# A change to a kernel

A Trainium2 kernel in raw Bass. Each change is traced through the code before it is run; then its result is given, and at the end why.

## The inputs

From the reference program:

~~~python
D_MODEL = 1024
BATCH = 1
SEQ = 512
DEPTH = 2
N_MIXERS = 2
N_RET_LAYERS = (DEPTH + 1) // 2
N_CONV_LAYERS = DEPTH // 2
RET_HEADS = 4
RET_DK = 256
RET_DV = 512
RET_QK = RET_HEADS * RET_DK
RET_V = RET_HEADS * RET_DV
RET_IN = 2 * RET_QK + 2 * RET_V
RET_CHUNK = 128
ROPE_BASE = 10000.0
CONV_WIDTH = 31
MOE_GROUPS = 4
MOE_EXPERTS_PER_GROUP = 8
MOE_EXPERTS = MOE_GROUPS * MOE_EXPERTS_PER_GROUP
MOE_TOPK = 2
MOE_FF = 512
MOE_BLOCK = 128
NORM_EPS = 1e-6
kernel_name = "hybrid_retention_conformer_hmoe"
_drawn_inputs = setup_inputs
def setup_inputs(seed: int = 0) -> dict:
    key = jax.random.key(seed)
    ks = iter(jax.random.split(key, 32))
    D = D_MODEL
    f32 = jnp.float32
    def nrm(shape, scale):
        return jax.random.normal(next(ks), shape, f32) * scale
    x = jax.random.normal(next(ks), (BATCH, SEQ, D), f32)
    offs = jax.random.randint(next(ks), (BATCH, 1), 0, 1024, dtype=jnp.int32)
    positions = (jnp.arange(SEQ, dtype=jnp.int32)[None, :] + offs).astype(jnp.int32)
    return {
        "x": x,
        "positions": positions,
        "norm_mix_g": 1.0 + nrm((DEPTH, D), 0.01),
        "norm_ffn_g": 1.0 + nrm((DEPTH, D), 0.01),
        "ret_w_in": nrm((N_RET_LAYERS, D, RET_IN), D ** -0.5),
        "ret_head_g": 1.0 + nrm((N_RET_LAYERS, RET_V), 0.01),
        "ret_w_out": nrm((N_RET_LAYERS, RET_V, D), RET_V ** -0.5),
        "conv_w_pw1": nrm((N_CONV_LAYERS, D, 2 * D), D ** -0.5),
        "conv_b_pw1": nrm((N_CONV_LAYERS, 2 * D), 0.01),
        "conv_w_dw": nrm((N_CONV_LAYERS, CONV_WIDTH, D), CONV_WIDTH ** -0.5),
        "conv_b_dw": nrm((N_CONV_LAYERS, D), 0.01),
        "conv_ln_g": 1.0 + nrm((N_CONV_LAYERS, D), 0.01),
        "conv_ln_b": nrm((N_CONV_LAYERS, D), 0.01),
        "conv_w_pw2": nrm((N_CONV_LAYERS, D, D), D ** -0.5),
        "conv_b_pw2": nrm((N_CONV_LAYERS, D), 0.01),
        "moe_w_rg": nrm((DEPTH, D, MOE_GROUPS), D ** -0.5),
        "moe_b_rg": nrm((DEPTH, MOE_GROUPS), 0.01),
        "moe_w_re": nrm((DEPTH, D, MOE_EXPERTS), D ** -0.5),
        "moe_b_re": nrm((DEPTH, MOE_EXPERTS), 0.01),
        "moe_w_gate": nrm((DEPTH, MOE_EXPERTS, D, MOE_FF), D ** -0.5),
        "moe_w_up": nrm((DEPTH, MOE_EXPERTS, D, MOE_FF), D ** -0.5),
        "moe_w_down": nrm((DEPTH, MOE_EXPERTS, MOE_FF, D), MOE_FF ** -0.5),
        "final_norm_g": 1.0 + nrm((D,), 0.01),
    }
def setup_inputs(seed=0):
    import zlib
    import numpy as np
    out = dict(_drawn_inputs(seed))
    spreads = {}
    factors = {'ret_head_g': 12.794,
     'conv_b_pw1': 3.908,
     'conv_b_dw': 3.539,
     'conv_ln_g': 33.315,
     'conv_ln_b': 32.31,
     'conv_b_pw2': 21.432,
     'moe_b_rg': 15.118,
     'final_norm_g': 32.057,
     'norm_ffn_g': 5.572,
     'moe_b_re': 4.593}
    for name, (base, spread) in spreads.items():
        noise = np.random.default_rng([zlib.crc32(name.encode()), seed]).standard_normal(out[name].shape)
        drawn = base * np.exp(spread * noise) if base else spread * noise
        out[name] = jnp.asarray(drawn.astype(out[name].dtype))
    for name, factor in factors.items():
        out[name] = (out[name] * factor).astype(out[name].dtype)
    return out
~~~

## The kernel

This version passes the check below. Parts that the changes do not touch are left out, as marked.

~~~python
from contextlib import ExitStack
import numpy as np
import concourse.bass as bass
from concourse import mybir
ALU = mybir.AluOpType
ACT = mybir.ActivationFunctionType
F32 = mybir.dt.float32
F32R = mybir.dt.float32r
I32 = mybir.dt.int32
U32 = mybir.dt.uint32
AX = mybir.AxisListType.X
P = 128
S = 512
D = 1024
NT = S // P
KT = D // P
HEADS, DK, DV = 4, 256, 512
QK, RV = HEADS * DK, HEADS * DV
WIDTH = 31
PAD = WIDTH - 1
NG, NPG = 4, 8
NE = NG * NPG
FF = 512
NL = 2
EPS = 1e-6
BLK = 32
QW = D // 4
GRP = 8
NBLK = 72
BIG = 1.0e6
FAR = 1.0e30
SLOT = 4096
NSLOT = 6
NWT = 4
TILES = 8
C_ID, C_TRI, C_ONE, C_IOTA, C_MOD = 0, 128, 256, 384, 456
C_INV, C_QOFF, C_REV4, C_REV32, C_A, C_TOK = 584, 585, 586, 590, 622, 630
NCONST = 638
G_MIX, G_FFN, G_HEAD, B_PW1, B_DW, LN_G, LN_B, W_DW = 0, 16, 32, 48, 64, 72, 80, 88
NPAR = W_DW + KT * WIDTH
SPARE = (NE - 3, NE - 2, NE - 1)
PE_CHANNELS = (2, 3)
DVE_CHANNELS = (0, 1, 4, 5, 6, 7)
SHARED, SHARED_TAPS = 7, 10
TWO_PI = 6.283185307179586
PI = 3.1415925
ROUND = 12582912.0
TURN = (6.28125, 0.0019350051879882812, 3.0199159819567e-07)
class Link:
    def __init__(self, eng, sem):
        self.eng, self.sem, self.n = eng, sem, 0
    def sent(self, ins):
        ins.then_inc(self.sem, 1)
        self.n = self.n + 1
    def wait(self):
        self.eng.wait_ge(self.sem, self.n)
    def done(self, ins):
        self.sent(ins)
        self.wait()
def program(nc, x_in, pos_in, const_in, decay_in, par_in, w_in, w_out, w_pw1, w_pw2, b_pw2,
            w_router, b_router, w_gate, w_up, w_down, g_final, out):
    with ExitStack() as ctx:
        def sb(name, shape, dt=F32):
            return ctx.enter_context(nc.sbuf_tensor(name, shape, dt))
        def sem(name):
            return ctx.enter_context(nc.semaphore(name))
        def sems(name, n):
            return [sem(f"{name}{i}") for i in range(n)]
        def next_tensor():
            return -(-nc.sbuf_base // 32) * 32
        ps = ctx.enter_context(nc.psum_tensor("ps", [P, 8, 512], F32))
# ... lines 72 to 75 left out
        hT = sb("hT", [P, KT, S])
        area_a_at = next_tensor()
        area_a = sb("area_a", [P, 4096])
        area_b = sb("area_b", [P, KT * (S + PAD)])
        area_c_at = next_tensor()
        area_c = sb("area_c", [P, 6144])
        trig = sb("trig", [P, 2, S])
        const = sb("const", [P, NCONST])
        par = sb("par", [P, NPAR])
        wr = sb("wr", [P, NL, KT, NG + NE])
        bias_2 = sb("bias_2", [1, D])
        bias_r = sb("bias_r", [P, NL, NG + NE])
        small = sb("small", [P, 64])
        cum = sb("cum", [P, NE + 2], I32)
        idx = sb("idx", [P, 2, NBLK], I32)
        idx_g = sb("idx_g", [P, GRP], I32)
        idx_s = sb("idx_s", [P, GRP], I32)
# ... lines 93 to 97 left out
        aT_e = sb("aT_e", [P, P])
        def over(name, shape, under, words):
            return nc.alloc_sbuf_tensor_at(name, shape, F32R, offset=under + 4 * words)
        hT_hi = over("hT_hi", [P, KT, S], hT_at, 0)
        w_hi = over("w_hi", [P, NWT, 512], ring_at, 4 * SLOT)
        w_lo = over("w_lo", [P, NWT, 512], ring_at, 4 * SLOT + NWT * 512)
        hT_lo = over("hT_lo", [P, KT, S], ring_at, 5 * SLOT)
        oT_hi = over("oT_hi", [P, NT, S], area_a_at, 2048)
        oT_lo = over("oT_lo", [P, NT, S], area_c_at, 2048)
        ident = const[:, C_ID:C_ID + P]
        tri = const[:, C_TRI:C_TRI + P]
        ones = const[:, C_ONE:C_ONE + P]
        eps = small[:, 0:1]
        ss = small[:, 4:8]
# ... lines 112 to 122 left out
        qT = area_c[:, 0:1024].rearrange("p (d s) -> p d s", d=2)
        kT = area_c[:, 1024:2048].rearrange("p (d s) -> p d s", d=2)
        tmp = area_c[:, 2048:4096].rearrange("p (d s) -> p d s", d=4)
        decay = area_c[:, 4096:6144].rearrange("p (h s) -> p h s", h=HEADS)
        z = area_c[:, 0:4096].rearrange("p (c s) -> p c s", c=KT)
        sig = area_c[:, 4096:5120].rearrange("p (b s) -> p b s", b=2)
        ln_root, ln_scale = sig[:, 0, :], sig[:, 1, :]
# ... lines 130 to 132 left out
        logits = area_b[:, 0:144].rearrange("p (i e) -> p i e", i=NT)
        le = area_b[:, 144:272].rearrange("p (i e) -> p i e", i=NT)
        eq = area_b[:, 272:400].rearrange("p (i e) -> p i e", i=NT)
        onehot = area_b[:, 400:656]
        before = area_b[:, 656:944]
        work = area_b[:, 944:1200].rearrange("p (j e) -> p j e", j=8)
        group_hot = area_b[:, 1200:1216].rearrange("p (i g) -> p i g", i=NT)
        pick, best, second, gate = (area_b[:, 1216 + 4 * n:1220 + 4 * n] for n in range(4))
        rank, base = area_b[:, 1232:1240], area_b[:, 1240:1248]
        ranki, blki = area_b[:, 1248:1256].bitcast(I32), area_b[:, 1256:1264].bitcast(I32)
        count, blocks, upto = area_b[:, 1264:1296].bitcast(I32), area_b[:, 1296:1328], area_b[:, 1328:1360]
        logitsT = area_b[0:NG + NE, 1408:1408 + S]
        spare = [hT[:, :, :].rearrange("p k s -> p (k s)"), area_c[:, 0:SLOT], area_b[:, 0:SLOT]]
        gfin = trig[:, :, :].rearrange("p a s -> p (a s)")
        slot_hot = area_c[:, 0:1024].rearrange("p (j s) -> p j s", j=8)
        block_hot = area_c[:, 1024:1024 + 16 * NBLK].rearrange("p (j b) -> p j b", j=8)
        hg_in = area_a[:, 0:GRP * QW].rearrange("p (b c) -> p b c", b=GRP)
        y_out = area_c[:, 4096:4096 + GRP * QW].rearrange("p (b c) -> p b c", b=GRP)
        xn_dram = [nc.dram_tensor(f"xn_dram{l}", [4 * S, QW], F32, kind="Internal").ap() for l in range(NL)]
        y_dram = [nc.dram_tensor(f"y_dram{l}", [8 * S, QW], F32, kind="Internal").ap() for l in range(NL)]
        slot_loaded = sems("slot_loaded", NSLOT)
        x_loaded = sems("x_loaded", NT)
        const_loaded = sem("const_loaded")
        decay_loaded = sem("decay_loaded")
        par_loaded = sem("par_loaded")
        pos_loaded = sem("pos_loaded")
# ... lines 159 to 165 left out
        pool_link = sem("pool_link")
# ... lines 167 to 171 left out
        hi_ready, lo_ready, tile_used = sem("hi_ready"), sem("lo_ready"), sem("tile_used")
        hThi_ready, hTlo_ready, oTlo_ready = sem("hThi_ready"), sem("hTlo_ready"), sem("oTlo_ready")
        combined = sem("combined")
        trig_arg = sem("trig_arg")
        trig_ready = sem("trig_ready")
        sc_mm, pv_mm, tr_mm = (sem(n) for n in ("sc_mm", "pv_mm", "tr_mm"))
        rot_ready, sT_ready, on_ready, x_added = (
# ... lines 179 to 188 left out
        def both(name):
            return sems(name, NL)
        wts_ready, rstd_ready, logitT_ready, logitT_mm, logit_mm, exp_arg, exp_ready, onehot_ready, rank_mm, cum_ready, spread_ready, idx_mm, idx_ready = (
            both(n) for n in ("wts_ready", "rstd_ready", "logitT_ready", "logitT_mm", "logit_mm", "exp_arg", "exp_ready", "onehot_ready", "rank_mm", "cum_ready",
                              "spread_ready", "idx_mm", "idx_ready"))
        gathered = [sems(f"gathered{l}_", GRP) for l in range(NL)]
# ... lines 195 to 201 left out
        def expert_base(l, s):
            early = sum(slots_of[e % 2][2] == s for e in SPARE)
            return after_ret[s] + l * (16 * (NE // 2 - early) + in_conv[s])
# ... lines 205 to 210 left out
        def tile_column(output, k):
            return (k % 4) * D + (k // 4) * 512 if output else k * 512
        block = ctx.enter_context(nc.Block())
        @block.sync
        def _(sp):
            def load_columns(s, w, k, lo, n, at=0):
                dst = ring[:, s, :].rearrange("p (k c) -> p k c", k=k)[:, :, at:at + n]
                sp.dma_start(dst, w[:, bass.ds(lo, n)].rearrange("(k p) c -> p k c", p=P)) \
                    .then_inc(slot_loaded[s], 16)
            def load_rows(s, w, lo, n):
                k = n // P
                dst = ring[:, s, :].rearrange("p (k c) -> p k c", k=k)
                sp.dma_start(dst, w[bass.ds(lo, n), :].rearrange("(k p) c -> p k c", p=P)) \
                    .then_inc(slot_loaded[s], 16)
            def load_head_qk(h):
                load_columns(0, w_in, KT, h * DK, DK)
                load_columns(0, w_in, KT, h * DK + QK, DK, at=DK)
            for i in range(NT):
                sp.dma_start(x[:, i, :], x_in[i * P:(i + 1) * P, :]).then_inc(x_loaded[i], 16)
            load_head_qk(0)
            load_columns(1, w_in, KT, 2 * QK, DV)
# ... lines 232 to 243 left out
            def first_experts(l, tiles):
                sources = [(w_gate, 0, D), (w_up, 0, D), (w_down, 0, FF), (w_gate, 1, D), (w_up, 1, D), (w_down, 1, FF)]
                for s, (w, e, n) in enumerate(sources):
                    if s < 4:
                        sp.wait_ge(lo_ready, tiles[s])
                    elif s == 4:
                        sp.wait_ge(tile_used, NWT + tiles[4])
                    load_rows(s, w[l, e], 0, n)
# ... lines 252 to 321 left out
        def _(pool):
            def split_lo(n, place, s, at):
                pool.wait_ge(hi_ready, n + 1)
                nc.gpsimd.tensor_tensor(w_lo[:, place, :], ring[:, s, at:at + 512],
                                        w_hi[:, place, :].bitcast(F32), ALU.subtract).then_inc(lo_ready, 1)
            with pool.Fori(0, HEADS) as h:
                for s in range(4):
                    for k in range(TILES):
                        split_lo(4 * TILES * h + (s * TILES + k), k % NWT, s, tile_column(s == 3, k))
            gather_bound, scatter_bound = pool.to_reg(4 * S - 1), pool.to_reg(8 * S - 1)
            for l in range(NL):
                def gather(b):
                    pool.indirect_dma_start(
                        hg_in[:, b, :], None, xn_dram[l],
                        bass.IndirectOffsetOnAxis(ap=idx_g[:, b:b + 1].bitcast(U32), axis=0),
                        bounds_check=gather_bound, oob_is_err=False).then_inc(gathered[l][b], 16)
                def scatter(b):
                    pool.indirect_dma_start(
                        y_dram[l], bass.IndirectOffsetOnAxis(ap=idx_s[:, b:b + 1].bitcast(U32), axis=0),
                        y_out[:, b, :], None, bounds_check=scatter_bound, oob_is_err=False) \
                        .then_inc((scattered_lo if b < GRP // 2 else scattered_hi)[l], 16)
                if l == 1:
                    for n in range(pw1_tiles + 2 * TILES):
# ... lines 345 to 349 left out
                pool.sem_inc(y_free[l], GRP)
                for b in range(GRP):
                    gather(b)
                    if b >= GRP // 2:
                        pool.wait_ge(gathered[l][b - GRP // 2], 16)
                        pool.sem_inc(rows_in[l], 1)
                total = pool.value_load(cum[0:1, NE:NE + 1], min_val=NE, max_val=NBLK - GRP)
                steps = pool.value_load(cum[0:1, NE + 1:NE + 2], min_val=NE // GRP - 1, max_val=NBLK // GRP - 2)
                for b in range(GRP):
                    pool.wait_ge(gathered[l][b], 16)
                with pool.Fori(0, steps) as g:
                    pool.tensor_copy(idx_g[:, :], idx[:, 1, bass.ds(GRP * g + GRP, GRP)]).then_inc(idx_copied[l], 1)
                    pool.tensor_copy(idx_s[:, :], idx[:, 0, bass.ds(GRP * g, GRP)]).then_inc(idx_copied[l], 1)
                    pool.wait_ge(idx_copied[l], 2 * g + 3)
                    for b in range(GRP):
                        ahead = (b + GRP // 2) % GRP
                        pool.wait_ge(gathered[l][ahead], 16 * g + (16 if ahead > b else 32))
                        pool.sem_inc(rows_in[l], 1)
                        pool.wait_ge(staged[l], GRP * g + (b + 1))
# ... lines 369 to 392 left out
        def _(act):
            link = Link(act, act_link)
            def norm_roots(n, x_ready):
                for i in range(NT):
                    x_ready(i)
                    link.done(nc.scalar.activation(xn[:, i, :], x[:, i, :], ACT.Square, accum_out=ss[:, i:i + 1]))
                    nc.scalar.activation(rt[:, i:i + 1], ss[:, i:i + 1], ACT.Sqrt, bias=eps,
                                         scale=1.0 / D).then_inc(root_ready, 1)
            def split_hi(n, place, s, at):
                act.wait_ge(tile_used, n + 1)
                nc.scalar.copy(w_hi[:, place, :], ring[:, s, at:at + 512]).then_inc(hi_ready, 1)
            def norm_hi(n, m, gain):
                for k in range(KT):
                    act.wait_ge(hT_mm, KT * n + k + 1)
                    nc.scalar.activation(hT_hi[:, k, :], ps[:, k, :], ACT.Copy,
                                         scale=par[:, gain + k:gain + k + 1]).then_inc(hThi_ready, 1)
            def turned_x(n):
                for k in range(0, KT, 2):
                    act.wait_ge(hT_mm, KT * n + k + 1)
                    nc.scalar.copy(hT[:, k, :], ps[:, k, :]).then_inc(hT_even, 1)
            def expert_norm(l):
                act.wait_ge(rstd_ready[l], 1)
                for i in range(NT):
                    nc.scalar.activation(xn[:, i, :], x[:, i, :], ACT.Copy, scale=rstd[:, i:i + 1]) \
                        .then_inc(xn_ready, 1)
# ... lines 418 to 432 left out
                        .then_inc(y_ready[l], 1)
                act.wait_ge(y_ready[l], total)
                act.sem_inc(y_ready[l], GRP)
            act.dma_start(const[:, :], const_in).then_inc(const_loaded, 16)
            act.dma_start(par[:, :], par_in).then_inc(par_loaded, 16)
            act.dma_start(area_b[:, 0:S].bitcast(I32), pos_in.partition_broadcast(P)).then_inc(pos_loaded, 16)
            act.dma_start(wr[:, :, :, :], w_router).then_inc(par_loaded, 16)
            act.dma_start(bias_2[:, :], b_pw2).then_inc(par_loaded, 16)
            act.dma_start(bias_r[:, :, :].rearrange("p l e -> p (l e)"), b_router.partition_broadcast(P)) \
                .then_inc(par_loaded, 16)
            act.wait_ge(pad_zero, 1)
            norm_roots(0, lambda i: act.wait_ge(x_loaded[i], 16))
            act.wait_ge(par_loaded, 64)
            norm_hi(0, 0, G_MIX)
            act.wait_ge(trig_arg, 1)
            nc.scalar.activation(trig[:, :, :], trig[:, :, :], ACT.Sin).then_inc(trig_ready, 1)
            with act.Fori(0, HEADS) as h:
                def split(s, first, last):
                    for k in range(first, last):
                        split_hi(4 * TILES * h + (s * TILES + k), k % NWT, s, tile_column(s == 3, k))
# ... lines 453 to 485 left out
            def split_conv(first, last):
                for n in range(first, last):
                    if n % TILES == 0:
                        s = n // TILES % 4
                        act.wait_ge(slot_loaded[s], expert_base(1, s) - in_conv[s] + (32 if n < pw1_tiles else 48))
                    split_hi(ret_tiles + n, n % NWT, n // TILES % 4, tile_column(False, n % TILES))
# ... lines 492 to 530 left out
        def _(pe):
            def turn_norm(n):
                for k in range(KT):
                    for i in range(NT):
                        if k == 0:
                            pe.wait_ge(xn_ready, 4 * n + i + 1)
                        last = nc.tensor.transpose(ps[:, k, i * P:(i + 1) * P], xn[:, i, k * P:(k + 1) * P], ident)
                    last.then_inc(hT_mm, 1)
            def turn_x(added, count):
                for k in range(KT):
                    for i in range(NT):
                        if k == 0:
                            pe.wait_ge(added, count - NT)
                        elif k == KT // 2:
                            pe.wait_ge(added, count - NT + i + 1)
                        last = nc.tensor.transpose(ps[:, k, i * P:(i + 1) * P], x[:, i, k * P:(k + 1) * P], ident)
                    last.then_inc(hT_mm, 1)
            def three(at, lhs, rhs, start, stop):
                nc.tensor.matmul(at, lhs[0], rhs[0], start=start, stop=False)
                nc.tensor.matmul(at, lhs[0], rhs[1], start=False, stop=False)
                return nc.tensor.matmul(at, lhs[1], rhs[0], start=False, stop=stop)
            def product(number, bank, weights_stand, operand=None, last=True, tiles=range(TILES), split=None):
                tokens = operand or (hT_hi, hT_lo)
                for k in tiles:
# ... lines 555 to 560 left out
                    for m in range(4):
# ... lines 562 to 566 left out
                        else:
                            ins = three(ps[:, bank + m, :], [t[:, row, cols] for t in tokens], w, start, stop)
                    ins.then_inc(tile_used, 1)
            def route(l):
                for k in range(KT):
                    pe.wait_ge(hT_odd if k % 2 else hT_even, 4 * l + k // 2 + 1)
                    last = nc.tensor.matmul(ps[0:NG + NE, 0, :], wr[:, l, k, :], hT[:, k, :],
                                            start=(k == 0), stop=(k == KT - 1))
                last.then_inc(logitT_mm[l], 1)
                pe.wait_ge(logitT_ready[l], 1)
                for i in range(NT):
                    last = nc.tensor.transpose(ps[:, 1, i * 64:i * 64 + NG + NE], logitsT[:, i * P:(i + 1) * P],
                                               ident[0:NG + NE, 0:NG + NE])
                last.then_inc(logit_mm[l], 1)
                pe.wait_ge(onehot_ready[l], 1)
                nc.tensor.matmul(ps[:, 5, 0:8 * NE], tri, onehot[:, :], start=True, stop=False)
                nc.tensor.matmul(ps[:, 5, 0:8 * NE], ones, before[:, 0:8 * NE], start=False, stop=True)
                nc.tensor.matmul(ps[:, 6, 0:NE], ones, before[:, 8 * NE:9 * NE], start=True, stop=True) \
                    .then_inc(rank_mm[l], 1)
                pe.wait_ge(spread_ready[l], 1)
                for j in range(8):
                    last = nc.tensor.matmul(ps[:, 7, 0:2 * NBLK], slot_hot[:, j, :], block_hot[:, j, :],
                                            start=(j == 0), stop=(j == 7))
                last.then_inc(idx_mm[l], 1)
            def turn_block(l, t):
                pe.wait_ge(staged[l], t + 1)
                for c in range(2):
                    last = nc.tensor.transpose(ps[:, 1, c * P:(c + 1) * P], hg[:, c * P:(c + 1) * P], ident)
                last.then_inc(t1_mm[l], 1)
            def one_block(l, t, pair, s_gate, s_up, s_down, early=None):
                gate_up = ring[:, s_gate:s_gate + 2, :].rearrange("p w (k f) -> p w k f", k=KT)
                down = (ring[:, s_down, :] if early is None else spare[early]).rearrange("p (k d) -> p k d", k=4)
# ... lines 599 to 639 left out
                def tile(s):
                    return lambda k: 4 * TILES * h + (s * TILES + k)
# ... lines 642 to 706 left out
        def _(dve):
            link = Link(dve, dve_link)
            V = nc.vector
            def scale_norm(n, tiles=range(NT)):
                for i in tiles:
                    dve.wait_ge(root_ready, 4 * n + i + 1)
                    link.done(V.reciprocal(rstd[:, i:i + 1], rt[:, i:i + 1]))
                    if n < 4:
                        V.tensor_scalar(xn[:, i, :], x[:, i, :], rstd[:, i:i + 1], None, ALU.mult) \
                            .then_inc(xn_ready, 1)
                    else:
                        V.scalar_tensor_tensor(out=xn[:, i, :], in0=x[:, i, :], scalar=rstd[:, i:i + 1],
                                               in1=gfin[:, :], op0=ALU.mult, op1=ALU.mult).then_inc(xn_ready, 1)
            def turned_x(n):
                for k in range(1, KT, 2):
                    dve.wait_ge(hT_mm, KT * n + k + 1)
                    V.tensor_copy(hT[:, k, :], ps[:, k, :]).then_inc(hT_odd, 1)
            def expert_norm(l, n):
                dve.wait_ge(root_ready, 4 * n + NT)
                V.reciprocal(rstd[:, :], rt[:, :]).then_inc(rstd_ready[l], 1)
            def norm_lo(n, m, gain):
                for k in range(KT):
                    dve.wait_ge(hThi_ready, KT * m + k + 1)
                    V.scalar_tensor_tensor(out=hT_lo[:, k, :], in0=ps[:, k, :], scalar=par[:, gain + k:gain + k + 1],
                                           in1=hT_hi[:, k, :].bitcast(F32), op0=ALU.mult, op1=ALU.subtract) \
                        .then_inc(hTlo_ready, 1)
            def first_max(l, scores, best, rev, n, oh):
                shape = [P, NT, n]
                link.done(V.tensor_tensor(eq[:, :, 0:n], scores, best.unsqueeze(2).to_broadcast(shape), ALU.is_equal))
                link.done(V.tensor_tensor(eq[:, :, 0:n], eq[:, :, 0:n], rev.unsqueeze(1).to_broadcast(shape), ALU.mult))
                link.done(V.tensor_reduce(pick[:, :], eq[:, :, 0:n], AX, ALU.max))
                link.done(V.tensor_tensor(oh, eq[:, :, 0:n], pick[:, :].unsqueeze(2).to_broadcast(shape), ALU.is_equal))
            def route(l):
                dve.wait_ge(logitT_mm[l], 1)
                V.tensor_copy(logitsT, ps[0:NG + NE, 0, :]).then_inc(logitT_ready[l], 1)
                dve.wait_ge(logit_mm[l], 1)
                dve.wait_ge(rstd_ready[l], 1)
                for i in range(NT):
                    link.sent(V.scalar_tensor_tensor(out=logits[:, i, :], in0=ps[:, 1, i * 64:i * 64 + NG + NE],
                                                     scalar=rstd[:, i:i + 1], in1=bias_r[:, l, :],
                                                     op0=ALU.mult, op1=ALU.add))
                link.wait()
                lg = logits[:, :, 0:NG]
                link.done(V.tensor_reduce(best[:, :], lg, AX, ALU.max))
# ... lines 751 to 755 left out
                for i in range(NT):
                    link.sent(V.tensor_tensor(
                        le[:, i, :].rearrange("p (g e) -> p g e", g=NG),
                        logits[:, i, NG:NG + NE].rearrange("p (g e) -> p g e", g=NG),
                        group_hot[:, i, :].unsqueeze(2).to_broadcast([P, NG, NPG]), ALU.add))
                link.wait()
                rev = const[:, C_REV32:C_REV32 + NE]
                oh = onehot[:, :].rearrange("p (j e) -> p j e", j=8)
                link.done(V.tensor_reduce(best[:, :], le[:, :, :], AX, ALU.max))
                first_max(l, le[:, :, :], best[:, :], rev, NE, oh[:, 0:NT, :])
                link.done(V.scalar_tensor_tensor(out=le[:, :, :], in0=oh[:, 0:NT, :], scalar=-3.0 * FAR,
                                                 in1=le[:, :, :], op0=ALU.mult, op1=ALU.add))
                link.done(V.tensor_reduce(second[:, :], le[:, :, :], AX, ALU.max))
                V.tensor_tensor(expert_exp, second[:, :], best[:, :], ALU.subtract).then_inc(exp_arg[l], 1)
                first_max(l, le[:, :, :], second[:, :], rev, NE, oh[:, NT:2 * NT, :])
                link.done(V.memset(before[:, 0:NE], 0.0))
                for j in range(8):
                    ins = V.tensor_tensor(before[:, (j + 1) * NE:(j + 2) * NE], before[:, j * NE:(j + 1) * NE],
                                          onehot[:, j * NE:(j + 1) * NE], ALU.add)
                    if j < 7:
                        link.done(ins)
                ins.then_inc(onehot_ready[l], 1)
                dve.wait_ge(rank_mm[l], 1)
                link.done(V.tensor_scalar(count[:, :], ps[:, 6, 0:NE], BLK - 1.0, None, ALU.add))
                link.done(V.tensor_single_scalar(count[:, :], count[:, :], 5, ALU.arith_shift_right))
                link.done(V.tensor_scalar(blocks[:, :], count[:, :], 1.0, None, ALU.max))
                link.done(V.tensor_tensor_scan(upto[:, :], blocks[:, :], blocks[:, :], 0.0, ALU.add, ALU.bypass))
# ... lines 783 to 794 left out
                link.done(V.tensor_single_scalar(ranki[:, :], ranki[:, :], BLK - 1, ALU.bitwise_and))
                link.done(V.tensor_copy(rank[:, :], ranki[:, :]))
                link.done(V.tensor_tensor(base[:, :], base[:, :], blki[:, :], ALU.add))
                link.sent(V.tensor_tensor(slot_hot[:, :, :],
                                          const[:, C_MOD:C_MOD + P].unsqueeze(1).to_broadcast([P, 8, P]),
                                          rank[:, :].unsqueeze(2).to_broadcast([P, 8, P]), ALU.is_equal))
                link.done(V.tensor_tensor(block_hot[:, :, 0:NBLK],
                                          const[:, C_IOTA:C_IOTA + NBLK].unsqueeze(1).to_broadcast([P, 8, NBLK]),
                                          base[:, :].unsqueeze(2).to_broadcast([P, 8, NBLK]), ALU.is_equal))
                link.done(V.tensor_tensor(block_hot[:, :, NBLK:2 * NBLK], block_hot[:, :, 0:NBLK],
                                          const[:, C_TOK:C_TOK + 8].unsqueeze(2).to_broadcast([P, 8, NBLK]), ALU.mult))
                V.tensor_tensor(block_hot[:, :, 0:NBLK], block_hot[:, :, 0:NBLK],
                                const[:, C_A:C_A + 8].unsqueeze(2).to_broadcast([P, 8, NBLK]), ALU.mult) \
                    .then_inc(spread_ready[l], 1)
                dve.wait_ge(idx_mm[l], 1)
                dve.wait_ge(spread_ready[l], 1)
                table = before[:, 0:2 * NBLK]
                link.done(V.tensor_scalar(table, ps[:, 7, 0:2 * NBLK], 0.0, BIG, ALU.is_equal, ALU.mult))
                link.done(V.tensor_tensor(table, table, ps[:, 7, 0:2 * NBLK], ALU.add))
                V.tensor_scalar(idx[:, :, :], table.rearrange("p (a b) -> p a b", a=2), 4.0, const[:, C_QOFF:C_QOFF + 1],
                                ALU.mult, ALU.add).then_inc(idx_ready[l], 1)
                dve.wait_ge(exp_ready[l], 2)
                link.done(V.tensor_reduce(gate[:, :], group_exp.rearrange("p (i g) -> p i g", i=NT), AX, ALU.add))
# ... lines 818 to 822 left out
            def turned_block(l, t, gain):
                for c in range(2):
                    ins = V.tensor_tensor(
                        hgT[:, :, :].rearrange("p (q c) s -> p c q s", c=2)[:, c],
                        ps[:, 1, c * P:(c + 1) * P].rearrange("p (q s) -> p q s", q=4),
                        par[:, gain:gain + KT].rearrange("p (q c) -> p c q", c=2)[:, c].unsqueeze(2)
                        .to_broadcast([P, 4, BLK]), ALU.mult)
                ins.then_inc(hgT_ready[l], 1)
            def stage(l, t):
                dve.wait_ge(rows_in[l], t + 1)
                V.tensor_copy(hg[:, :], area_a[:, bass.ds((t % GRP) * QW, QW)]).then_inc(staged[l], 1)
# ... lines 834 to 849 left out
            def combine(l, n):
                dve.wait_ge(wts_ready[l], 1)
                for i in range(NT):
                    dve.wait_ge(y_loaded[l][i], 16)
                    for k in range(2):
# ... lines 855 to 857 left out
                        if k == 0:
                            link.done(ins)
                    ins.then_inc(combined, 1)
                    if i > 0:
                        scale_norm(n, [i - 1])
                scale_norm(n, [NT - 1])
            V.memset(small[:, 0:4], EPS).then_inc(pad_zero, 1)
            link.done(V.memset(cum[:, 0:1], 0))
            dve.wait_ge(const_loaded, 16)
            dve.wait_ge(pos_loaded, 16)
            ang, turns, low, wrap = (tmp[:, n, :] for n in range(4))
            sin, cos = trig[:, 0, :], trig[:, 1, :]
            link.done(V.tensor_copy(ang, area_b[:, 0:S].bitcast(I32)))
            link.done(V.tensor_scalar(ang, ang, const[:, C_INV:C_INV + 1], None, ALU.mult))
            link.done(V.tensor_scalar(turns, ang, 1.0 / TWO_PI, ROUND, ALU.mult, ALU.add))
            link.done(V.tensor_scalar(turns, turns, ROUND, None, ALU.subtract))
            for part in TURN:
                link.done(V.scalar_tensor_tensor(out=ang, in0=turns, scalar=-part, in1=ang, op0=ALU.mult, op1=ALU.add))
            link.done(V.tensor_scalar(low, ang, TWO_PI / 4, None, ALU.add))
            link.done(V.tensor_scalar(wrap, low, PI, -TWO_PI, ALU.is_gt, ALU.mult))
            link.done(V.tensor_tensor(low, low, wrap, ALU.add))
            link.done(V.tensor_scalar(sin, ang, PI, -PI, ALU.min, ALU.max))
            V.tensor_scalar(cos, low, PI, -PI, ALU.min, ALU.max).then_inc(trig_arg, 1)
            scale_norm(0)
            dve.wait_ge(par_loaded, 64)
            norm_lo(0, 0, G_MIX)
            V.sem_inc(x_added, 8)
            for l in range(NL):
                gains = par[:, G_FFN + KT * l:G_FFN + KT * (l + 1)].unsqueeze(2).to_broadcast([P, KT, NG + NE])
                link.done(V.tensor_tensor(wr[:, l], wr[:, l], gains, ALU.mult))
            dve.wait_ge(trig_ready, 1)
            dve.wait_ge(decay_loaded, 16)
            with dve.Fori(0, HEADS) as h:
                for n, dst in enumerate((qT, kT)):
# ... lines 892 to 898 left out
                    V.tensor_tensor(tmp[:, 2, :], lo, sin, ALU.mult)
                    V.tensor_tensor(tmp[:, 3, :], hi, cos, ALU.mult).then_inc(dve_head, 1)
                    dve.wait_ge(dve_head, 2 * h + (n + 1))
                    V.tensor_tensor(dst[:, 0, :], tmp[:, 0, :], tmp[:, 1, :], ALU.subtract).then_inc(rot_ready, 1)
# ... lines 903 to 935 left out
            def glu(j):
                for c in (2 * j, 2 * j + 1):
                    dve.wait_ge(sig_ready, c + 1)
                    V.scalar_tensor_tensor(out=uT[:, c, PAD:PAD + S], in0=ps[:, 4 * (j % 2) + c % 2, :],
                                           scalar=par[:, B_PW1 + c:B_PW1 + c + 1], in1=sig[:, c % 2, :],
                                           op0=ALU.add, op1=ALU.mult).then_inc(u_ready, 1)
# ... lines 942 to 980 left out
            def scale_z(k):
                V.tensor_tensor(z[:, k, :], z[:, k, :], ln_scale, ALU.mult).then_inc(zn_ready, 1)
# ... lines 983 to 1001 left out
_NAMES = ("x_in", "pos_in", "const_in", "decay_in", "par_in", "w_in", "w_out", "w_pw1", "w_pw2", "b_pw2",
# ... lines 1003 to 1024 left out
def kernel(**inputs):
# ... lines 1026 to 1028 left out
    const, decay = shape_constants()
    def columns(w):
        return w.reshape(-1, P).T
# ... lines 1032 to 1046 left out
    aps = [nc.dram_tensor(n, arrays[n].shape, mybir.dt.from_np(arrays[n].dtype), kind="ExternalInput").ap()
           for n in _NAMES]
    out = nc.dram_tensor("out", (S, D), F32, kind="ExternalOutput").ap()
# ... lines 1050 to 1053 left out
~~~

## The check

Each version is built for the chip and then run in the instruction-level simulator with its race detector on. The run must end, and the outputs must be finite and agree with the reference within bounds. A version can fail by a data race, a semaphore race, a deadlock, NaN or inf, wrong values, a read of memory that it has not written, or a refusal by the build. The simulator fills memory that was never written with NaN and refuses most reads of bytes that still belong to an earlier tile.

## Change 1, to the kernel above

~~~diff
--- before.py
+++ after.py
@@ -76,6 +76,7 @@
         hT = sb("hT", [P, KT, S])
         area_a_at = next_tensor()
         area_a = sb("area_a", [P, 4096])
+        area_b_at = next_tensor()
         area_b = sb("area_b", [P, KT * (S + PAD)])
         area_c_at = next_tensor()
         area_c = sb("area_c", [P, 6144])
@@ -86,6 +87,7 @@
         bias_2 = sb("bias_2", [1, D])
         bias_r = sb("bias_r", [P, NL, NG + NE])
         small = sb("small", [P, 64])
+        counting = sb("counting", [P, 2, P], F32R)
         cum = sb("cum", [P, NE + 2], I32)
         idx = sb("idx", [P, 2, NBLK], I32)
         idx_g = sb("idx_g", [P, GRP], I32)
@@ -104,8 +106,10 @@
         hT_lo = over("hT_lo", [P, KT, S], ring_at, 5 * SLOT)
         oT_hi = over("oT_hi", [P, NT, S], area_a_at, 2048)
         oT_lo = over("oT_lo", [P, NT, S], area_c_at, 2048)
+        onehot_r = over("onehot_r", [P, (NT * 2 + 1) * NE], area_b_at, 400)
+        slot_hot_r = over("slot_hot_r", [P, 8, P], area_c_at, 0)
+        block_hot_r = over("block_hot_r", [P, 8, 2 * NBLK], area_c_at, 8 * P)
         ident = const[:, C_ID:C_ID + P]
-        tri = const[:, C_TRI:C_TRI + P]
         ones = const[:, C_ONE:C_ONE + P]
         eps = small[:, 0:1]
         ss = small[:, 4:8]
@@ -123,6 +127,8 @@
         qT = area_c[:, 0:1024].rearrange("p (d s) -> p d s", d=2)
         kT = area_c[:, 1024:2048].rearrange("p (d s) -> p d s", d=2)
         tmp = area_c[:, 2048:4096].rearrange("p (d s) -> p d s", d=4)
+        ang, turns, low, wrap = (tmp[:, n, :] for n in range(4))
+        sin, cos = trig[:, 0, :], trig[:, 1, :]
         decay = area_c[:, 4096:6144].rearrange("p (h s) -> p h s", h=HEADS)
         z = area_c[:, 0:4096].rearrange("p (c s) -> p c s", c=KT)
         sig = area_c[:, 4096:5120].rearrange("p (b s) -> p b s", b=2)
@@ -133,8 +139,7 @@
         logits = area_b[:, 0:144].rearrange("p (i e) -> p i e", i=NT)
         le = area_b[:, 144:272].rearrange("p (i e) -> p i e", i=NT)
         eq = area_b[:, 272:400].rearrange("p (i e) -> p i e", i=NT)
-        onehot = area_b[:, 400:656]
-        before = area_b[:, 656:944]
+        table = area_b[:, 688:688 + 2 * NBLK]
         work = area_b[:, 944:1200].rearrange("p (j e) -> p j e", j=8)
         group_hot = area_b[:, 1200:1216].rearrange("p (i g) -> p i g", i=NT)
         pick, best, second, gate = (area_b[:, 1216 + 4 * n:1220 + 4 * n] for n in range(4))
@@ -144,8 +149,7 @@
         logitsT = area_b[0:NG + NE, 1408:1408 + S]
         spare = [hT[:, :, :].rearrange("p k s -> p (k s)"), area_c[:, 0:SLOT], area_b[:, 0:SLOT]]
         gfin = trig[:, :, :].rearrange("p a s -> p (a s)")
-        slot_hot = area_c[:, 0:1024].rearrange("p (j s) -> p j s", j=8)
-        block_hot = area_c[:, 1024:1024 + 16 * NBLK].rearrange("p (j b) -> p j b", j=8)
+        block_hot = area_c[:, 3328:3328 + 8 * NBLK].rearrange("p (j b) -> p j b", j=8)
         hg_in = area_a[:, 0:GRP * QW].rearrange("p (b c) -> p b c", b=GRP)
         y_out = area_c[:, 4096:4096 + GRP * QW].rearrange("p (b c) -> p b c", b=GRP)
         xn_dram = [nc.dram_tensor(f"xn_dram{l}", [4 * S, QW], F32, kind="Internal").ap() for l in range(NL)]
@@ -172,6 +176,7 @@
         hi_ready, lo_ready, tile_used = sem("hi_ready"), sem("lo_ready"), sem("tile_used")
         hThi_ready, hTlo_ready, oTlo_ready = sem("hThi_ready"), sem("hTlo_ready"), sem("oTlo_ready")
         combined = sem("combined")
+        angle_ready = sem("angle_ready")
         trig_arg = sem("trig_arg")
         trig_ready = sem("trig_ready")
         sc_mm, pv_mm, tr_mm = (sem(n) for n in ("sc_mm", "pv_mm", "tr_mm"))
@@ -225,6 +230,8 @@
             def load_head_qk(h):
                 load_columns(0, w_in, KT, h * DK, DK)
                 load_columns(0, w_in, KT, h * DK + QK, DK, at=DK)
+            sp.dma_start(area_b[:, 0:S].bitcast(I32), pos_in.partition_broadcast(P)).then_inc(pos_loaded, 16)
+            sp.dma_start(const[:, :], const_in).then_inc(const_loaded, 16)
             for i in range(NT):
                 sp.dma_start(x[:, i, :], x_in[i * P:(i + 1) * P, :]).then_inc(x_loaded[i], 16)
             load_head_qk(0)
@@ -324,6 +331,13 @@
                 pool.wait_ge(hi_ready, n + 1)
                 nc.gpsimd.tensor_tensor(w_lo[:, place, :], ring[:, s, at:at + 512],
                                         w_hi[:, place, :].bitcast(F32), ALU.subtract).then_inc(lo_ready, 1)
+            link = Link(pool, pool_link)
+            pool.wait_ge(angle_ready, 1)
+            link.done(nc.gpsimd.tensor_scalar(low, ang, TWO_PI / 4, None, ALU.add))
+            link.done(nc.gpsimd.tensor_scalar(wrap, low, PI, -TWO_PI, ALU.is_gt, ALU.mult))
+            link.done(nc.gpsimd.tensor_tensor(low, low, wrap, ALU.add))
+            nc.gpsimd.tensor_scalar(sin, ang, PI, -PI, ALU.min, ALU.max).then_inc(trig_arg, 1)
+            nc.gpsimd.tensor_scalar(cos, low, PI, -PI, ALU.min, ALU.max).then_inc(trig_arg, 1)
             with pool.Fori(0, HEADS) as h:
                 for s in range(4):
                     for k in range(TILES):
@@ -350,8 +364,8 @@
                 pool.sem_inc(y_free[l], GRP)
                 for b in range(GRP):
                     gather(b)
-                    if b >= GRP // 2:
-                        pool.wait_ge(gathered[l][b - GRP // 2], 16)
+                    if 2 <= b < GRP // 2 + 2:
+                        pool.wait_ge(gathered[l][b - 2], 16)
                         pool.sem_inc(rows_in[l], 1)
                 total = pool.value_load(cum[0:1, NE:NE + 1], min_val=NE, max_val=NBLK - GRP)
                 steps = pool.value_load(cum[0:1, NE + 1:NE + 2], min_val=NE // GRP - 1, max_val=NBLK // GRP - 2)
@@ -433,9 +447,7 @@
                         .then_inc(y_ready[l], 1)
                 act.wait_ge(y_ready[l], total)
                 act.sem_inc(y_ready[l], GRP)
-            act.dma_start(const[:, :], const_in).then_inc(const_loaded, 16)
             act.dma_start(par[:, :], par_in).then_inc(par_loaded, 16)
-            act.dma_start(area_b[:, 0:S].bitcast(I32), pos_in.partition_broadcast(P)).then_inc(pos_loaded, 16)
             act.dma_start(wr[:, :, :, :], w_router).then_inc(par_loaded, 16)
             act.dma_start(bias_2[:, :], b_pw2).then_inc(par_loaded, 16)
             act.dma_start(bias_r[:, :, :].rearrange("p l e -> p (l e)"), b_router.partition_broadcast(P)) \
@@ -444,7 +456,7 @@
             norm_roots(0, lambda i: act.wait_ge(x_loaded[i], 16))
             act.wait_ge(par_loaded, 64)
             norm_hi(0, 0, G_MIX)
-            act.wait_ge(trig_arg, 1)
+            act.wait_ge(trig_arg, 2)
             nc.scalar.activation(trig[:, :, :], trig[:, :, :], ACT.Sin).then_inc(trig_ready, 1)
             with act.Fori(0, HEADS) as h:
                 def split(s, first, last):
@@ -579,13 +591,16 @@
                                                ident[0:NG + NE, 0:NG + NE])
                 last.then_inc(logit_mm[l], 1)
                 pe.wait_ge(onehot_ready[l], 1)
-                nc.tensor.matmul(ps[:, 5, 0:8 * NE], tri, onehot[:, :], start=True, stop=False)
-                nc.tensor.matmul(ps[:, 5, 0:8 * NE], ones, before[:, 0:8 * NE], start=False, stop=True)
-                nc.tensor.matmul(ps[:, 6, 0:NE], ones, before[:, 8 * NE:9 * NE], start=True, stop=True) \
-                    .then_inc(rank_mm[l], 1)
+                nc.tensor.matmul(ps[:, 5, 0:9 * NE], counting[:, 0, :], onehot_r[:, :], start=True, stop=False)
+                for j in range(8):
+                    last = nc.tensor.matmul(
+                        ps[:, 5, (j + 1) * NE:9 * NE].rearrange("p (r e) -> p r e", e=NE), counting[:, 1, :],
+                        onehot_r[:, j * NE:(j + 1) * NE].unsqueeze(1).to_broadcast([P, 8 - j, NE]),
+                        start=False, stop=(j == 7))
+                last.then_inc(rank_mm[l], 1)
                 pe.wait_ge(spread_ready[l], 1)
                 for j in range(8):
-                    last = nc.tensor.matmul(ps[:, 7, 0:2 * NBLK], slot_hot[:, j, :], block_hot[:, j, :],
+                    last = nc.tensor.matmul(ps[:, 7, 0:2 * NBLK], slot_hot_r[:, j, :], block_hot_r[:, j, :],
                                             start=(j == 0), stop=(j == 7))
                 last.then_inc(idx_mm[l], 1)
             def turn_block(l, t):
@@ -730,12 +745,16 @@
                     V.scalar_tensor_tensor(out=hT_lo[:, k, :], in0=ps[:, k, :], scalar=par[:, gain + k:gain + k + 1],
                                            in1=hT_hi[:, k, :].bitcast(F32), op0=ALU.mult, op1=ALU.subtract) \
                         .then_inc(hTlo_ready, 1)
-            def first_max(l, scores, best, rev, n, oh):
+            def first_max(l, scores, best, rev, n, oh, ready=None):
                 shape = [P, NT, n]
                 link.done(V.tensor_tensor(eq[:, :, 0:n], scores, best.unsqueeze(2).to_broadcast(shape), ALU.is_equal))
                 link.done(V.tensor_tensor(eq[:, :, 0:n], eq[:, :, 0:n], rev.unsqueeze(1).to_broadcast(shape), ALU.mult))
                 link.done(V.tensor_reduce(pick[:, :], eq[:, :, 0:n], AX, ALU.max))
-                link.done(V.tensor_tensor(oh, eq[:, :, 0:n], pick[:, :].unsqueeze(2).to_broadcast(shape), ALU.is_equal))
+                ins = V.tensor_tensor(oh, eq[:, :, 0:n], pick[:, :].unsqueeze(2).to_broadcast(shape), ALU.is_equal)
+                if ready is None:
+                    link.done(ins)
+                else:
+                    ins.then_inc(ready, 1)
             def route(l):
                 dve.wait_ge(logitT_mm[l], 1)
                 V.tensor_copy(logitsT, ps[0:NG + NE, 0, :]).then_inc(logitT_ready[l], 1)
@@ -760,23 +779,18 @@
                         group_hot[:, i, :].unsqueeze(2).to_broadcast([P, NG, NPG]), ALU.add))
                 link.wait()
                 rev = const[:, C_REV32:C_REV32 + NE]
-                oh = onehot[:, :].rearrange("p (j e) -> p j e", j=8)
+                oh_r = onehot_r[:, 0:8 * NE].rearrange("p (j e) -> p j e", j=8)
+                oh = oh_r.bitcast(F32)
+                link.sent(V.tensor_scalar(onehot_r[:, 8 * NE:9 * NE], const[:, C_ONE:C_ONE + NE], 0.0, None, ALU.mult))
                 link.done(V.tensor_reduce(best[:, :], le[:, :, :], AX, ALU.max))
-                first_max(l, le[:, :, :], best[:, :], rev, NE, oh[:, 0:NT, :])
+                first_max(l, le[:, :, :], best[:, :], rev, NE, oh_r[:, 0:NT, :])
                 link.done(V.scalar_tensor_tensor(out=le[:, :, :], in0=oh[:, 0:NT, :], scalar=-3.0 * FAR,
                                                  in1=le[:, :, :], op0=ALU.mult, op1=ALU.add))
                 link.done(V.tensor_reduce(second[:, :], le[:, :, :], AX, ALU.max))
                 V.tensor_tensor(expert_exp, second[:, :], best[:, :], ALU.subtract).then_inc(exp_arg[l], 1)
-                first_max(l, le[:, :, :], second[:, :], rev, NE, oh[:, NT:2 * NT, :])
-                link.done(V.memset(before[:, 0:NE], 0.0))
-                for j in range(8):
-                    ins = V.tensor_tensor(before[:, (j + 1) * NE:(j + 2) * NE], before[:, j * NE:(j + 1) * NE],
-                                          onehot[:, j * NE:(j + 1) * NE], ALU.add)
-                    if j < 7:
-                        link.done(ins)
-                ins.then_inc(onehot_ready[l], 1)
+                first_max(l, le[:, :, :], second[:, :], rev, NE, oh_r[:, NT:2 * NT, :], onehot_ready[l])
                 dve.wait_ge(rank_mm[l], 1)
-                link.done(V.tensor_scalar(count[:, :], ps[:, 6, 0:NE], BLK - 1.0, None, ALU.add))
+                link.done(V.tensor_scalar(count[:, :], ps[:, 5, 8 * NE:9 * NE], BLK - 1.0, None, ALU.add))
                 link.done(V.tensor_single_scalar(count[:, :], count[:, :], 5, ALU.arith_shift_right))
                 link.done(V.tensor_scalar(blocks[:, :], count[:, :], 1.0, None, ALU.max))
                 link.done(V.tensor_tensor_scan(upto[:, :], blocks[:, :], blocks[:, :], 0.0, ALU.add, ALU.bypass))
@@ -795,20 +809,20 @@
                 link.done(V.tensor_single_scalar(ranki[:, :], ranki[:, :], BLK - 1, ALU.bitwise_and))
                 link.done(V.tensor_copy(rank[:, :], ranki[:, :]))
                 link.done(V.tensor_tensor(base[:, :], base[:, :], blki[:, :], ALU.add))
-                link.sent(V.tensor_tensor(slot_hot[:, :, :],
+                link.sent(V.tensor_tensor(slot_hot_r[:, :, :],
                                           const[:, C_MOD:C_MOD + P].unsqueeze(1).to_broadcast([P, 8, P]),
                                           rank[:, :].unsqueeze(2).to_broadcast([P, 8, P]), ALU.is_equal))
-                link.done(V.tensor_tensor(block_hot[:, :, 0:NBLK],
+                link.done(V.tensor_tensor(block_hot[:, :, :],
                                           const[:, C_IOTA:C_IOTA + NBLK].unsqueeze(1).to_broadcast([P, 8, NBLK]),
                                           base[:, :].unsqueeze(2).to_broadcast([P, 8, NBLK]), ALU.is_equal))
-                link.done(V.tensor_tensor(block_hot[:, :, NBLK:2 * NBLK], block_hot[:, :, 0:NBLK],
+                link.sent(V.tensor_tensor(block_hot_r[:, :, NBLK:2 * NBLK], block_hot[:, :, :],
                                           const[:, C_TOK:C_TOK + 8].unsqueeze(2).to_broadcast([P, 8, NBLK]), ALU.mult))
-                V.tensor_tensor(block_hot[:, :, 0:NBLK], block_hot[:, :, 0:NBLK],
+                V.tensor_tensor(block_hot_r[:, :, 0:NBLK], block_hot[:, :, :],
                                 const[:, C_A:C_A + 8].unsqueeze(2).to_broadcast([P, 8, NBLK]), ALU.mult) \
                     .then_inc(spread_ready[l], 1)
+                link.wait()
                 dve.wait_ge(idx_mm[l], 1)
                 dve.wait_ge(spread_ready[l], 1)
-                table = before[:, 0:2 * NBLK]
                 link.done(V.tensor_scalar(table, ps[:, 7, 0:2 * NBLK], 0.0, BIG, ALU.is_equal, ALU.mult))
                 link.done(V.tensor_tensor(table, table, ps[:, 7, 0:2 * NBLK], ALU.add))
                 V.tensor_scalar(idx[:, :, :], table.rearrange("p (a b) -> p a b", a=2), 4.0, const[:, C_QOFF:C_QOFF + 1],
@@ -865,23 +879,21 @@
             link.done(V.memset(cum[:, 0:1], 0))
             dve.wait_ge(const_loaded, 16)
             dve.wait_ge(pos_loaded, 16)
-            ang, turns, low, wrap = (tmp[:, n, :] for n in range(4))
-            sin, cos = trig[:, 0, :], trig[:, 1, :]
             link.done(V.tensor_copy(ang, area_b[:, 0:S].bitcast(I32)))
             link.done(V.tensor_scalar(ang, ang, const[:, C_INV:C_INV + 1], None, ALU.mult))
             link.done(V.tensor_scalar(turns, ang, 1.0 / TWO_PI, ROUND, ALU.mult, ALU.add))
             link.done(V.tensor_scalar(turns, turns, ROUND, None, ALU.subtract))
-            for part in TURN:
-                link.done(V.scalar_tensor_tensor(out=ang, in0=turns, scalar=-part, in1=ang, op0=ALU.mult, op1=ALU.add))
-            link.done(V.tensor_scalar(low, ang, TWO_PI / 4, None, ALU.add))
-            link.done(V.tensor_scalar(wrap, low, PI, -TWO_PI, ALU.is_gt, ALU.mult))
-            link.done(V.tensor_tensor(low, low, wrap, ALU.add))
-            link.done(V.tensor_scalar(sin, ang, PI, -PI, ALU.min, ALU.max))
-            V.tensor_scalar(cos, low, PI, -PI, ALU.min, ALU.max).then_inc(trig_arg, 1)
+            for n, part in enumerate(TURN):
+                ins = V.scalar_tensor_tensor(out=ang, in0=turns, scalar=-part, in1=ang, op0=ALU.mult, op1=ALU.add)
+                if n < 2:
+                    link.done(ins)
+            ins.then_inc(angle_ready, 1)
             scale_norm(0)
             dve.wait_ge(par_loaded, 64)
             norm_lo(0, 0, G_MIX)
             V.sem_inc(x_added, 8)
+            for n, at in enumerate((C_TRI, C_ONE)):
+                link.sent(V.tensor_copy(counting[:, n, :], const[:, at:at + P]))
             for l in range(NL):
                 gains = par[:, G_FFN + KT * l:G_FFN + KT * (l + 1)].unsqueeze(2).to_broadcast([P, KT, NG + NE])
                 link.done(V.tensor_tensor(wr[:, l], wr[:, l], gains, ALU.mult))
~~~

### Trace

1. The hunks, in order.
- `area_b_at` records the start of `area_b`; `counting` [P, 2, P] F32R is new, 1 KiB per partition.
- New F32R aliases: `onehot_r` (area_b words 400 to 688), `slot_hot_r` (area_c 0 to 1024), `block_hot_r` (area_c 1024 to 2176). `tri` goes.
- `ang, turns, low, wrap, sin, cos` move to the outer scope.
- `onehot`, `before` go; `table` is area_b 688 to 832; `block_hot` moves to area_c 3328 to 3904.
- New semaphore `angle_ready`.
- `pos_in` and `const_in` loads move from ACT to SP.
- Pool takes the last five trig instructions, with `Link(pool, pool_link)`.
- The first gathers raise `rows_in` on a new condition.
- ACT waits `trig_arg` 2.
- PE `route`: ranks and counts all in bank 5, F32R operands; bank 7 uses the `_r` names.
- `first_max` gains `ready`.
- DVE `route`: zero column block, one-hot writes under `oh_r`, count read from bank 5, TOK product now `link.sent` with `link.wait()` after the last spread write.
- DVE prologue: `angle_ready`, copies into `counting`.

2. Moved loads. DVE still has `dve.wait_ge(const_loaded, 16)` and `dve.wait_ge(pos_loaded, 16)`. PE reads `ident` after `xn_ready`, which DVE raises in `scale_norm(0)` after those waits. One DMA per semaphore, so 16 means landed. ACT keeps four DMAs on `par_loaded`: 64 as waited.

3. Trig chain. DVE trips n=0, 1 use `link.done`; n=2 raises `angle_ready` to 1, and Pool waits for it. `low`, `wrap`, `low` are each closed by `link.done`. `sin` reads `ang`, `cos` reads `low`; they write different halves of `trig` and each adds 1 to `trig_arg`. ACT's wait for 2 needs both. DVE rewrites `tmp` in the head loop only after `dve.wait_ge(trig_ready, 1)`, which follows both Pool reads. That chain orders Pool's use of `tmp`.

4. Does `pool_link` have another user? The semaphore is declared in the passing kernel, and no printed line there uses it. The new `Link` starts at n=0 and leaves it at 3. Pool lines 345 to 349 and 369 to 392 are left out. The printed lines show only three increments and waits for 1, 2, 3, each met by one increment.

5. Pool operands. All are fp32 SBUF, none PSUM. Whether `ALU.is_gt`, `min` and `max` in a two-op `tensor_scalar` are allowed on GpSimd, the Trainium skill does not say; it lists elementwise work there as slower, not barred. This stays a build risk.

6. Removed wait on the last `ang` write. Previously `link.done`. DVE's next instructions (`scale_norm`) touch `rstd`, `xn`, not `tmp`. Its next write of `tmp` is ordered through angle_ready, trig_arg, trig_ready.

7. `rows_in`. Old: b=4..7 wait `gathered[0..3]`. New: b=2..5 wait `gathered[l][b - 2]`, i.e. 0..3. Four increments either way, each after the full 16 of the matching gather; `stage(l, t)` for t=0..3 reads the same rows. In the loop, g=0, b=0 gives `ahead` 4 and the fifth increment, unchanged.

8. `counting`. Written by two `link.sent` copies under its own name; the following `link.done` on `wr` waits for the count n+3, which covers both. PE reads it after `onehot_ready[l]`, raised far later by DVE. Values 0 and 1 survive any float32r rounding.

9. `onehot_r` writers before PE reads all 288 columns. Columns 256 to 288: `const * 0.0`, sent, covered by the next `link.done`. Columns 0 to 128: first `first_max`, `link.done`. Columns 128 to 256: second `first_max`, raising `onehot_ready[l]`. All three write under the name `onehot_r`. `eq` ends at word 400, `table` starts at 688, `logitsT` at 1408: no overlap. `next_tensor()` rounds to 32 bytes as `area_a` is 16384 bytes, so `area_b_at` lands on the tensor's start. Earlier DVE uses of those words under `area_b` precede `logit_mm` waits and links as before.

10. Bank 5 arithmetic. First matmul: 288 fp32 columns, under 512, `start=True`, sets the written bits on columns 0 to 288; block 8 gets tri times zero = 0. Trip j=0 adds column sums of block 0 to columns 32 to 288 (8 repeats); j=4 adds block 4 to 160 to 288 (4 repeats); j=7 adds block 7 to 256 to 288. Block r ends as tri·onehot_r plus the sums of blocks below r, the old `tri` plus `ones·before`. Block 8 is the total over 8 blocks, the old bank 6 content, read by `count` at `8 * NE:9 * NE`. The Trainium skill's page "PSUM — Partial Sum Buffer" says a matmul without `first_mm` adds where the bit is set, so sub-range accumulation is right. Sums reach at most 1024, exact in fp32 PSUM. `last.then_inc(rank_mm[l], 1)` is sound because matmuls complete in program order.

11. Is the moving operand with a zero step legal? `to_broadcast([P, 8 - j, NE])` keeps dim 0 as partitions; the later dims are steps 0 and 1 within the row. Output is contiguous, sizes 256 down to 32, all even. Both operands are F32R. Any further float32r shape rule: the Trainium skill does not say. Open as a build risk, not shown to fail.

12. DVE reads `oh` later? Lines 783 to 794 are left out. The last write of `oh_r` now carries `onehot_ready` rather than a link. DVE next waits `rank_mm[l]`, raised by PE after its `onehot_ready` wait, so later DVE reads are ordered. Nothing rewrites `eq` or `pick` before that wait.

13. Spread writes. `slot_hot_r` sent; `block_hot` done, and that wait covers both. Then the TOK product into `block_hot_r[:, :, NBLK:2 * NBLK]` is `link.sent`, and the A product into `[:, :, 0:NBLK]` raises `spread_ready`. `link.wait()` comes after. PE waits only `spread_ready[l]` and reads both halves. Is the TOK write ordered before PE's read? The two DVE instructions write disjoint columns and only read `block_hot`. The PSUM page states the VectorE queue is strict FIFO; the measured hazard on the VectorE page concerns a following DVE read, not a later instruction's completion increment. The printed `turned_block` raises `hgT_ready` from the second of two writes, but that alone closes nothing. The order rests on FIFO: the increment fires at completion of the later instruction on the same in-order pipe. This is the thinnest edge in the change.

14. Precision in bank 7. `block_hot_r` holds `C_TOK` and `C_A` values; their definitions in `shape_constants` are left out. Gather indices are `4 * table + qoff` bounded by 2047 and 4095, so the values are at most about 1024 and integers. How many mantissa bits float32r keeps, the Trainium skill does not say; the kernel's hi/lo split shows it rounds. With 10 stored bits or more such integers stay exact. Each slot has at most one nonzero term.

15. Other overlaps. `block_hot` at 3328 to 3904 clears `block_hot_r` (ends 2176) and `y_out` (starts 4096). `table` 688 to 832 clears `work` at 944. After routing, `spare` loads overwrite area_c and area_b; their waits are left out. PE's reads end at `idx_mm`, which DVE waits before `idx_ready`, as before. Space grows by 1 KiB; the total cannot be formed, since `ring` and `x` are left out.

16. Weighing. No printed line gives a certain fault. Possible ones in order of meeting: a build refusal (steps 5, 11, space), the unseen `pool_link` use, the step 13 edge, float32r rounding of indices. The riskiest new access is PE's read of `block_hot_r[:, j, NBLK:2 * NBLK]`, closed by `.then_inc(spread_ready[l], 1)` on the following in-order DVE write. The version is expected to pass.

Verdict before the run: it passes the check (chance of passing: 62 in 100).

### Result

The version passed the check.

## Why change 1 passed

A near version read memory that it had not written, or went out of bounds:

~~~text
RuntimeError: Attempt to read data for sbuf tensor area_b (id: 10) accessed memory that's potentially conflicting with
  - onehot_r_55 (line 102, 
~~~

From that version to this one:

~~~diff
--- before.py
+++ after.py
@@ -140,5 +140,4 @@
         le = area_b[:, 144:272].rearrange("p (i e) -> p i e", i=NT)
         eq = area_b[:, 272:400].rearrange("p (i e) -> p i e", i=NT)
-        onehot = area_b[:, 400:656]
         table = area_b[:, 688:688 + 2 * NBLK]
         work = area_b[:, 944:1200].rearrange("p (j e) -> p j e", j=8)
@@ -781,6 +780,6 @@
                 link.wait()
                 rev = const[:, C_REV32:C_REV32 + NE]
-                oh = onehot[:, :].rearrange("p (j e) -> p j e", j=8)
                 oh_r = onehot_r[:, 0:8 * NE].rearrange("p (j e) -> p j e", j=8)
+                oh = oh_r.bitcast(F32)
                 link.sent(V.tensor_scalar(onehot_r[:, 8 * NE:9 * NE], const[:, C_ONE:C_ONE + NE], 0.0, None, ALU.mult))
                 link.done(V.tensor_reduce(best[:, :], le[:, :, :], AX, ALU.max))
~~~

The easiest place to break was the one-hot block, whose bytes now carry two names. `onehot_r = over("onehot_r", [P, (NT * 2 + 1) * NE], area_b_at, 400)` lies over `area_b` words 400 to 688, and `first_max` writes it through `oh_r`. DVE then reads words 400 to 528 as fp32 in `in0=oh[:, 0:NT, :]`. The line `oh = oh_r.bitcast(F32)` keeps that read on the tensor that wrote the bytes.

The near version kept `onehot = area_b[:, 400:656]` and built `oh` from it. It wrote as `onehot_r` and read as `area_b`, and the run stopped on a read of `area_b` "potentially conflicting with" `onehot_r_55`. The message, as far as it is printed, does not name the instruction; it is likely that `scalar_tensor_tensor`, the first printed read of `oh`.

The rule comes from the message and the check: for most reads, the simulator wants bytes read under the tensor that last wrote them. Ordering was not the issue, since `link.done(ins)` precedes the read in both versions. In the original kernel `onehot` was written and read under `area_b` alone, which protected it. Both views address the same bytes; the near version on a chip: not run.

The trace in hindsight. Step 9 came closest: it found all three writes under `onehot_r` before PE's read. It did not test the name behind DVE's read of `oh`, and step 12 checked only order, so `oh = oh_r.bitcast(F32)` was never cited; step 16 named another access as riskiest.

The pass settles, for build and simulator, the doubts of steps 4, 5, 11, 14 and the space in 15. Step 13 inferred completion order from queue order; the race detector accepted it, on the chip not run. Steps 4, 12, 14, 15 and the last sentence of 9 rested on left-out lines.

To carry over. When a change lays an F32R alias over an existing SBUF tensor and moves the writes to it, check every later read of those bytes, on every engine, for the tensor it names. The simulator refused a read through the underlying tensor, and accepted a `bitcast` of the alias.
